# A change to a kernel

A Trainium2 kernel in raw Bass. Each change is traced through the code before it is run; then its result is given, and at the end why.

## The inputs

From the reference program:

~~~python
D_MODEL = 1024
BATCH = 1
SEQ = 512
DEPTH = 1
RWKV_HEADS = 8
RWKV_HEAD_DIM = 64
RWKV_WIDTH = RWKV_HEADS * RWKV_HEAD_DIM
DECAY_LORA = 32
ICLR_LORA = 32
VRES_LORA = 32
GATE_LORA = 96
SGU_GROUPS = 4
SGU_WIDTH = 256
SGU_CHUNK = 128
CONV_WIDTH = 256
CONV_KERNEL = 31
N_BRANCHES = 3
OFF_R = 0
OFF_K = OFF_R + RWKV_WIDTH
OFF_V = OFF_K + RWKV_WIDTH
OFF_WL = OFF_V + RWKV_WIDTH
OFF_AL = OFF_WL + DECAY_LORA
OFF_GL = OFF_AL + ICLR_LORA
RWKV_COLS = OFF_GL + GATE_LORA
OFF_SGU = RWKV_COLS
OFF_CONV = OFF_SGU + 2 * SGU_WIDTH
OFF_GATE = OFF_CONV + 2 * CONV_WIDTH
IN_COLS = OFF_GATE + N_BRANCHES * D_MODEL
OFF_VRES = IN_COLS
N_EXPERTS = 32
N_GROUPS = 4
EXPERTS_PER_GROUP = N_EXPERTS // N_GROUPS
TOP_K = 2
D_EXPERT = 512
EXPERT_BLOCK = 256
ALPHA = (2 * DEPTH) ** 0.25
BETA = (8 * DEPTH) ** -0.25
LN_EPS = 1e-5
GN_EPS = 64e-5
kernel_name = 'hybrid_rwkv7_sgu_conformer_grouped_moe'
~~~

The reference program's inputs, by name, type and shape:

~~~text
x: float32 [1, 512, 1024]
w_in_first: float32 [1024, 5792]
w_in_rest: float32 [0, 1024, 5824]
rwkv_mu: float32 [1, 1696]
rwkv_mu_vres: float32 [0, 32]
rwkv_w0: float32 [1, 512]
rwkv_w_up: float32 [1, 32, 512]
rwkv_a0: float32 [1, 512]
rwkv_a_up: float32 [1, 32, 512]
rwkv_g_up: float32 [1, 96, 512]
rwkv_v0: float32 [0, 512]
rwkv_v_up: float32 [0, 32, 512]
rwkv_k_k: float32 [1, 512]
rwkv_k_a: float32 [1, 512]
rwkv_r_k: float32 [1, 8, 64]
rwkv_gn_g: float32 [1, 512]
rwkv_gn_b: float32 [1, 512]
rwkv_w_o: float32 [1, 512, 1024]
sgu_ln_g: float32 [1, 256]
sgu_ln_b: float32 [1, 256]
sgu_w: float32 [1, 4, 128, 128]
sgu_b: float32 [1, 4, 128]
sgu_w_o: float32 [1, 256, 1024]
conv_dw: float32 [1, 31, 256]
conv_db: float32 [1, 256]
conv_ln_g: float32 [1, 256]
conv_ln_b: float32 [1, 256]
conv_w_o: float32 [1, 256, 1024]
w_out: float32 [1, 1024, 1024]
ln1_g: float32 [1, 1024]
ln1_b: float32 [1, 1024]
router_w: float32 [1024, 32]
router_b: float32 [32]
moe_w_gate: float32 [1, 32, 1024, 512]
moe_w_up: float32 [1, 32, 1024, 512]
moe_w_down: float32 [1, 32, 512, 1024]
ln2_g: float32 [1, 1024]
ln2_b: float32 [1, 1024]
~~~

## The kernel

This version passes the check below. Parts that the changes do not touch are left out, as marked.

~~~python
from contextlib import ExitStack
import numpy as np
import concourse.bass as bass
from concourse import mybir
F32 = mybir.dt.float32
I32 = mybir.dt.int32
U32 = mybir.dt.uint32
ALU = mybir.AluOpType
ACT = mybir.ActivationFunctionType
AX_X = mybir.AxisListType.X
ADD, SUB, MUL, MAX = ALU.add, ALU.subtract, ALU.mult, ALU.max
P = 128
T, D = 512, 1024
KT = D // P
TT = T // P
HD = 64
RW = 512
HP = RW // P
LORA_W, LORA_A, LORA_G = 32, 32, 96
SGU = 256
CONV, TAPS = 256, 31
OFF_WL = 3 * RW
OFF_GL = OFF_WL + LORA_W + LORA_A
OFF_SGU = OFF_GL + LORA_G
OFF_CONV = OFF_SGU + 2 * SGU
OFF_GATE = OFF_CONV + 2 * CONV
ALPHA = 2 ** 0.25
LN_EPS, GN_EPS = 1e-5, 64e-5
DECAY_SCALE = float(np.exp(-0.5))
N_EXP, GROUPS, TOPK, FE = 32, 4, 2, 512
PER_GROUP = N_EXP // GROUPS
SLOTS = 64
MORE = T * TOPK // SLOTS - 1
PASSES = N_EXP + MORE + 1
GU = KT * 2 * FE
WD = FE // P * D
CHUNK = 2 * 2 * FE
NCH = (GU + WD) // CHUNK
BIG = 1e30
MU, W0, A0, KK_, KA_, RK_, GNG, GNB, CDB, CLG, CLB, CDW = 0, 14, 18, 22, 26, 30, 34, 38, 42, 44, 46, 48
N_PAR = CDW + 2 * TAPS
CONSTS = {}
def constant_table():
# ... lines 44 to 46 left out
    blocks = {
# ... lines 48 to 63 left out
        "multiples": SLOTS * np.arange(1, T // SLOTS)[None, :] + np.zeros((P, 1)),
        "half": np.arange(P)[:, None] // SLOTS,
    }
    at, parts = 0, []
    for name, b in blocks.items():
        CONSTS[name] = (at, b.shape[1])
        at += b.shape[1]
        parts.append(b.astype(np.float32))
    return np.ascontiguousarray(np.concatenate(parts, 1))
TABLE = constant_table()
FILL = {"prep": 13, "turned": 2, "scores": 5, "solve": 1, "chain": 1, "y": 3, "var": 0}
EARLY_FILL = {"v_norm": 8, "conv_sum": 8, "conv_sq": 4, "conv_norm": 12}
CHUNKS = T // HD
GATE_TILES, EARLY = 3 * D // P, 4
PAIR_GATES = (GATE_TILES - EARLY) // HP
FILL["var"] = PAIR_GATES * KT - sum(v * {"chain": CHUNKS - 1, "solve": 7}.get(k, 1) for k, v in FILL.items())
assert FILL["var"] >= 0 and sum(EARLY_FILL.values()) == EARLY * KT and (GATE_TILES - EARLY) % HP == 0
def column_tiles():
    tiles = [(OFF_CONV + P * i, P) for i in range(4)]
    tiles += [(OFF_SGU + SGU + P * i, P) for i in range(2)]
    tiles += [(OFF_SGU + P * i, P) for i in range(2)]
    tiles += [(OFF_WL, LORA_W + LORA_A), (OFF_GL, LORA_G)]
    tiles += [(OFF_GATE + P * g, P) for g in range(EARLY)]
    g = EARLY
    for hp in range(HP):
        tiles += [(RW * n + P * hp, P) for n in range(3)]
        tiles += [(OFF_GATE + P * (g + i), P) for i in range(PAIR_GATES)]
        g += PAIR_GATES
    return tiles
TILES = column_tiles()
RING = 4
V_TILES = (4, 5)
def phase_after(tile):
    if tile < 4:
        return tile + 1
    if tile < 6:
        return 8
    return tile + 3
class Gates:
    def __init__(self):
        self.done = 0
    def step(self, n):
        first = self.done
        self.done += n
        return range(first, self.done)
def phase_of_gate(g):
    if g < EARLY:
        return 12 + g
    pair, n = divmod(g - EARLY, PAIR_GATES)
    return 12 + EARLY + (3 + PAIR_GATES) * pair + 3 + n
def program(nc, x_tok, xT, w_in, par, table, lora, rows, sgu_b, sgu_wT, w_o, w_out, router_w, zeros, w_gu, w_down, out):
    with ExitStack() as ctx:
        def sb(name, shape, dt=F32):
            return ctx.enter_context(nc.sbuf_tensor(name, shape, dt))
        def sem(name):
            return ctx.enter_context(nc.semaphore(name))
        const = sb("const", [P, TABLE.shape[1]])
        par_sb = sb("par_sb", [P, N_PAR + 8])
        late_sb = sb("late_sb", [P, 2 * RW + 2 * T])
        lora_sb = late_sb[:, 0:2 * RW].rearrange("p (i n) -> p i n", i=2)
        xT_sb = sb("xT_sb", [P, KT, T])
        ring = sb("ring", [P, RING, KT, P])
        gates = sb("gates", [P, GATE_TILES, T])
        branches = sb("branches", [P, HP + 4, T])
        rwkv_out, sgu_out, conv_out = branches[:, 0:HP, :], branches[:, HP:HP + 2, :], branches[:, HP + 2:, :]
        raw = sb("raw", [P, 2, T + 1])
        wl_al, gl = late_sb[:, 2 * RW:2 * RW + T], late_sb[:, 2 * RW + T:2 * RW + 2 * T]
        ARENA = 23100
        arena = sb("arena", [P, ARENA])
        pass_sb = sb("pass_sb", [P, T + FE // 2])
        proj = ctx.enter_context(nc.psum_tensor("proj", [P, 2, T], F32))
        bank = ctx.enter_context(nc.psum_tensor("bank", [P, 6, T], F32))
        def C(name):
            at, n = CONSTS[name]
            return const[:, at:at + n]
        def par_col(c):
            return par_sb[:, c:c + 1]
        CLG_S, GNG_S, EPS_CONV, EPS_GN = N_PAR, N_PAR + 2, N_PAR + 6, N_PAR + 7
        class Cut:
            def __init__(self, base):
                self.at = base
            def __call__(self, n, **split):
                v = arena[:, self.at:self.at + n]
                self.at += n
                assert self.at <= ARENA, self.at
                return v.rearrange(split["r"], **split["k"]) if split else v
        cut = Cut(0)
        conv_val = cut(2 * T, r="p (i t) -> p i t", k=dict(i=2))
        conv_gate = cut(2 * T, r="p (i t) -> p i t", k=dict(i=2))
        PADDED = T + TAPS - 1
        conv_in = cut(2 * PADDED, r="p (i t) -> p i t", k=dict(i=2))
        conv_acc = cut(2 * T, r="p (i t) -> p i t", k=dict(i=2))
        conv_sq = cut(2 * T, r="p (i t) -> p i t", k=dict(i=2))
# ... lines 157 to 167 left out
        r_, k_ = cut(T), cut(T)
        iclr, decay = cut(T), cut(T)
        kk, sq = cut(T), cut(T)
        v_, cum, kh, inv, norm, kkn = (cut(T) for _ in range(6))
# ... lines 172 to 175 left out
        KS, VS = (slice(0, HD), slice(HD, P)), (slice(HD, P), slice(0, HD))
        def per_chunk(n):
            return cut(8 * n, r="p (h j n) -> p h j n", k=dict(h=2, j=TT))
        X0, Y0, Y1, Y2 = (per_chunk(P) for _ in range(4))
        V, AK = (per_chunk(HD) for _ in range(2))
        BR, KR = (per_chunk(P) for _ in range(2))
        L16, L16T, LX, ZT = (per_chunk(HD) for _ in range(4))
        E, ET = (arena[:, at:at + T].rearrange("p (h j n) -> p h j n", h=2, j=TT) for at in (8 * T, 10 * T))
# ... lines 184 to 190 left out
        wo_sb = cut(8 * D, r="p (k n) -> p k n", k=dict(k=8))
        routing_at = cut.at
        mtmp = cut(3 * T, r="p (i t) -> p i t", k=dict(i=3))
        xT_flat = xT_sb[:, :, :].rearrange("p k t -> p (k t)")
        x1 = ring[:, :, :, :].rearrange("p s k c -> p s (k c)")
        ln_rows = xT_flat[:, 0:2 * D].rearrange("p (i d) -> p i d", i=2)
        x1T = xT_flat[:, 2 * D:2 * D + 2 * KT * P].rearrange("p (b k t) -> p b k t", b=2, k=KT)
        SETS = 4
        gates_flat = gates[:, :, :].rearrange("p g t -> p (g t)")
        homes = [gates_flat, arena[:, 0:GU + WD], arena[:, GU + WD:GU + WD + 5 * CHUNK], late_sb[:, :],
                 ring[:, :, :, :].rearrange("p s k c -> p s (k c)").rearrange("p s n -> p (s n)"), xT_flat,
                 branches[:, :, :].rearrange("p k t -> p (k t)")]
        pieces = [h[:, n * CHUNK:(n + 1) * CHUNK] for h, k in zip(homes, (6, 6, 5, 1, 2, 2, 2)) for n in range(k)]
# ... lines 204 to 215 left out
        at = CONSTS["ident"][0] + P
# ... lines 217 to 225 left out
        def late(where, flat, n):
            at = place[where]
            place[where] += n
            return flat[:, at:at + n]
# ... lines 230 to 242 left out
        idx_tab, row_tab, idx_now, row_now, more_i, extra_i, first_i = (
            late("raw", raw_flat, n).bitcast(I32) for n in (PASSES, PASSES, 1, 1, 1, N_EXP, N_EXP))
        warm = late("raw", raw_flat, 2)
        assert place["raw"] <= 2 * (T + 1)
        x1_dram = nc.dram_tensor("x1_rows", (T * 2, D // 2), F32).ap()
        y_dram = nc.dram_tensor("y_rows", (T * TOPK * 2, D // 2), F32).ap()
        s_x = [sem(f"xT_in{n}") for n in range(KT // 2)]
        s_const, s_par, s_small, s_lnrows, s_sgub = map(sem, ["const_in", "par_in", "sgu_par_in", "ln_rows_in", "sgu_bias_in"])
        s_win = [sem(f"ring_in{i}") for i in range(RING)]
        s_proj = sem("proj_done")
        s_projfree = sem("proj_read")
        s_rawfree = sem("raw_read")
        s_dve = sem("dve_seq")
        s_pool = sem("pool_seq")
        s_masked = sem("sgu_w_masked")
        s_convin, s_pads = sem("conv_in_ready"), sem("pads_zeroed")
        s_scaled = sem("gains_scaled")
        s_convacc, s_convsum, s_convsq, s_convvar, s_convn = map(sem, ["conv_acc", "conv_sum", "conv_sq", "conv_var", "conv_norm"])
# ... lines 261 to 264 left out
        s_norm, s_yroot, s_lnvar, s_lnroot = map(sem, ["kk_norm", "y_deviation", "ln_variance", "ln_deviation"])
        s_lora_in = sem("lora_in")
        s_lora, s_th = sem("lora_shifted"), sem("lora_activated")
        s_z, s_iclr, s_decay = map(sem, ["z_in_psum", "iclr_ready", "decay_ready"])
        s_sq, s_ss, s_pr, s_bs, s_ch = map(sem, ["kk_squared", "kk_norm_psum", "rk_product", "bonus_psum", "channels_ready"])
        s_v = sem("v_ready")
# ... lines 271 to 295 left out
        @block.sync
        def _(sp):
            wv = w_in.rearrange("(k p) c -> p k c", p=P)
            for k in range(0, KT, 2):
                sp.dma_start(xT_sb[:, k:k + 2, :], xT[:, k:k + 2, :]).then_inc(s_x[k // 2], 16)
                for n in range(2):
                    sp.dma_start(ring[:, n, k:k + 2, :], wv[:, k:k + 2, TILES[n][0]:TILES[n][0] + P]).then_inc(s_x[k // 2], 16)
            for n, (c0, w) in enumerate(TILES):
                if n < 2:
                    continue
                if n >= RING:
                    sp.wait_ge(s_proj, phase_after(n - RING))
                sp.dma_start(ring[:, n % RING, :, 0:w], wv[:, :, c0:c0 + w]).then_inc(s_win[n % RING], 16)
                if n == RING - 1:
                    sp.dma_start(const[:, :], table).then_inc(s_const, 16)
                    sp.dma_start(lora_sb[:, :, :], lora).then_inc(s_lora_in, 16)
            sp.wait_ge(s_dm, 20 * HP)
            for i in range(2):
                sp.dma_start(wo_sb[:, :, T * i:T * i + T], w_o.rearrange("(k p) n -> p k n", p=P)[:, :, T * i:T * i + T]).then_inc(s_wo[i], 16)
            sp.wait_ge(s_out, HP)
            sp.dma_start(rw_sb[:, :, :], router_w.rearrange("(k p) e -> p k e", p=P)).then_inc(s_rw, 16)
            sp.dma_start(rb_sb[:, :], rows[:, 2 * SGU + 4 * D:].partition_broadcast(P).rearrange("p a e -> p (a e)")).then_inc(s_rw, 16)
            sp.dma_start(wout_sb, w_out.rearrange("(k p) n -> p k n", p=P)).then_inc(s_wout, 16)
            sp.wait_ge(s_proj, phase_after(len(TILES) - 1))
            sp.dma_start(x1, x_tok.rearrange("(c p) d -> p c d", p=P)).then_inc(s_xtok, 16)
            sp.dma_start(ln_rows, rows[:, 2 * SGU:2 * SGU + 2 * D].partition_broadcast(P).rearrange("p a (i d) -> p (a i) d", i=2)).then_inc(s_lnrows, 16)
            def chunk_src(e, c):
                n = c * CHUNK
                return w_gu[e, :, n:n + CHUNK] if n < GU else w_down[e, :, n - GU:n - GU + CHUNK]
            def load(b, c, e):
                sp.dma_start(w_chunk[b][c], chunk_src(e, c)).then_inc(s_w[b][c], 16)
# ... lines 327 to 350 left out
            def reload(e, b, used):
                for c in range(NCH):
                    sp.wait_ge(s_used, used + c + 2)
                    n = c * CHUNK
                    src = w_gu[bass.ds(e, 1), :, n:n + CHUNK] if n < GU else w_down[bass.ds(e, 1), :, n - GU:n - GU + CHUNK]
                    sp.dma_start(w_chunk[b][c], src.rearrange("a p n -> (a p) n")).then_inc(s_w[b][c], 16)
# ... lines 357 to 375 left out
        def _(pool):
# ... lines 377 to 379 left out
            for g in range(4):
                pool.dma_start(sgu_bias[HD * (g % 2):HD * (g % 2) + HD, g // 2, :],
                               sgu_b[g:g + 1, :].partition_broadcast(HD).rearrange("p a q -> p (a q)")).then_inc(s_sgub, 16)
            pool.memset(conv_in[:, :, 0:TAPS - 1], 0.0).then_inc(s_pads, 1)
            pool.memset(raw[:, :, 0:1], 0.0).then_inc(s_pads, 1)
            pool.wait_ge(s_small, 32)
            pool.affine_select(out=sgu_w, in_=sgu_w, compare_op=ALU.is_ge, fill=0.0, base=0,
# ... lines 387 to 420 left out
            def gather(p):
                pool.tensor_copy(idx_now[:, 0:1], idx_tab[:, bass.ds(p, 1)]).then_inc(s_idx, 1)
                pool.wait_ge(s_idx, p + 1)
                pool.sem_inc(s_begun, 1)
                pool.indirect_dma_start(xe, None, x1_dram, bass.IndirectOffsetOnAxis(ap=idx_now[:, 0:1], axis=0),
                                        bounds_check=last_half_row, oob_is_err=False).then_inc(s_xe, 16)
            def next_tokens(p):
                pool.wait_ge(s_xe, p * 16 + 16)
                pool.wait_ge(s_xeTp, p + 1)
                gather(p + 1)
            def scatter(p):
                pool.tensor_copy(row_now[:, 0:1], row_tab[:, bass.ds(p, 1)]).then_inc(s_row, 1)
                pool.wait_ge(s_row, p + 1)
                pool.wait_ge(s_ye, p + 2)
                pool.sem_inc(s_begun, 1)
                pool.indirect_dma_start(y_dram, bass.IndirectOffsetOnAxis(ap=row_now[:, 0:1], axis=0), y_e, None,
                                        bounds_check=last_row, oob_is_err=False).then_inc(s_yst, 16)
            def one_pass(p):
                next_tokens(p + 2)
                pool.wait_ge(s_yst, p * 16 + 16)
                scatter(p + 1)
            gather(0)
            next_tokens(0)
            next_tokens(1)
            scatter(0)
            with pool.Fori(0, N_EXP - 2) as i:
                one_pass(i)
            pool.wait_ge(s_more, 1)
            more = pool.value_load(more_i[0:1, 0:1], min_val=0, max_val=MORE)
            with pool.If(more > 0):
                with pool.Fori(0, more) as i:
                    one_pass(i + (N_EXP - 2))
            pool.wait_ge(s_yst, more * 16 + 16 * (N_EXP - 1))
            scatter(more + (N_EXP - 1))
            pool.wait_ge(s_xe, more * 16 + 16 * (N_EXP + 1))
        @block.scalar
        def _(act):
            act.dma_start(par_sb[:, 0:N_PAR], par).then_inc(s_par, 16)
            state_ = {"phase": 0, "raw": 0, "seq": 0}
            def take(out, func, rows_=P, **kw):
                ph = state_["phase"]
                act.wait_ge(s_proj, ph + 1)
                n = SGU if 4 <= ph < 8 else T
                act.activation(out, proj[0:rows_, ph % 2, 0:n], func, **kw).then_inc(s_projfree, 1)
                state_["phase"] += 1
            def take_raw(rows_=P):
                n = state_["raw"]
                if n == 0:
                    act.wait_ge(s_pads, 2)
                if n >= 2:
                    act.wait_ge(s_rawfree, n - 1)
                ph = state_["phase"]
                act.wait_ge(s_proj, ph + 1)
                act.activation(raw[0:rows_, n % 2, 1:T + 1], proj[0:rows_, ph % 2, :], ACT.Copy).then_inc(s_projfree, 1)
                state_["phase"] += 1
                state_["raw"] += 1
            for i in range(2):
                take(conv_val[:, i, :], ACT.Copy)
            for i in range(2):
                take(conv_gate[:, i, :], ACT.Sigmoid)
            for c in range(TT):
                take(sgu_v[:, c, :], ACT.Gelu)
            for i in range(2):
                take(sgu_u[:, i, :], ACT.Gelu)
            take_raw(LORA_W + LORA_A)
            take_raw(LORA_G)
            gate = Gates()
            def evac_gates(n):
                for mm in gate.step(n):
                    if mm % KT == KT - 1:
                        g = mm // KT
                        assert state_["phase"] == phase_of_gate(g)
                        take(gates[:, g, :], ACT.Sigmoid)
            act.wait_ge(s_vstat, 1)
            act.activation(sgu_rs, sgu_rs, ACT.Sqrt).then_inc(s_vroot, 1)
            evac_gates(EARLY_FILL["v_norm"])
            act.wait_ge(s_lora, 2)
            act.activation(wl_al[0:LORA_W, :], wl_al[0:LORA_W, :], ACT.Tanh).then_inc(s_th, 1)
            act.activation(gl[0:LORA_G, :], gl[0:LORA_G, :], ACT.Sigmoid).then_inc(s_th, 1)
            evac_gates(EARLY_FILL["conv_sum"])
            evac_gates(EARLY_FILL["conv_sq"])
            act.wait_ge(s_scaled, 1)
            act.wait_ge(s_convvar, 1)
            act.activation(conv_rs, bank[:, 1, :], ACT.Sqrt, bias=par_col(EPS_CONV)).then_inc(s_convroot, 1)
            for i in range(2):
                act.wait_ge(s_convn, i + 1)
                act.wait_ge(s_scaled, 1)
                act.activation(conv_out[:, i, :], conv_sq[:, i, :], ACT.Silu, bias=par_col(CLB + i),
                               scale=par_col(CLG_S + i)).then_inc(s_convout, 1)
            evac_gates(EARLY_FILL["conv_norm"])
            act.wait_ge(s_early, 1)
            for hp in range(HP):
                take_raw()
                take_raw()
                act.wait_ge(s_z, hp + 1)
                act.activation(decay, bank[:, 0, :], ACT.Sigmoid, bias=par_col(W0 + hp)).then_inc(s_decay, 1)
                act.activation(iclr, bank[:, 1, :], ACT.Sigmoid, bias=par_col(A0 + hp)).then_inc(s_iclr, 1)
                act.wait_ge(s_cumlog, hp + 1)
                act.activation(cum, inv, ACT.Exp, scale=-DECAY_SCALE)
                act.activation(inv, inv, ACT.Exp, scale=DECAY_SCALE).then_inc(s_cum, 1)
                take_raw()
                act.wait_ge(s_ss, hp + 1)
                act.activation(norm, bank[:, 2, :], ACT.Sqrt).then_inc(s_norm, 1)
                evac_gates(FILL["prep"])
                act.wait_ge(s_tr, 4 * hp + 1)
                for h in range(2):
                    act.activation(X0[:, h, :, KS[h]],
                                   bank[:, 2, :].rearrange("p (j c) -> p j c", j=TT)[:, :, h * HD:(h + 1) * HD],
                                   ACT.Copy).then_inc(s_tma, 1)
                act.wait_ge(s_tr, 4 * hp + 2)
                act.activation(V, bank[:, 5, :].rearrange("p (j h n) -> p h j n", j=TT, h=2), ACT.Copy).then_inc(s_tma, 1)
                evac_gates(FILL["turned"])
                evac_gates(FILL["scores"])
                def out(stage, *copies):
                    for g in range(2):
                        act.wait_ge(s_dm, 20 * hp + 2 * (stage - 1) + g + 1)
                        for dst, b in copies:
                            d = dst(g)
                            n = d.shape[-1]
                            ins = act.activation(d, bank[:, 3 * g + b, 0:TT * n].rearrange("p (j n) -> p j n", j=TT), ACT.Copy)
                        ins.then_inc(s_da, 1)
                out(1, (lambda g: E[:, g], 0))
# ... lines 543 to 555 left out
                act.wait_ge(s_var, hp + 1)
                act.activation(yrs, bank[:, 1, :], ACT.Sqrt, bias=par_col(EPS_GN)).then_inc(s_yroot, 1)
                evac_gates(FILL["var"])
            for c in range(TT + 1):
# ... lines 560 to 562 left out
                if c:
                    act.wait_ge(s_x1Tp, c)
                    b = 2 * ((c - 1) % 2)
                    act.activation(x1T[:, (c - 1) % 2, :, :], bank[:, b:b + 2, :].rearrange("p b (k t) -> p (b k) t", k=4), ACT.Copy).then_inc(s_x1T, 1)
                    act.dma_start(x1_dram.rearrange("(t h) d -> t (h d)", h=2)[(c - 1) * P:c * P, :], x1[:, c - 1, :]).then_inc(s_x1st, 16)
            act.wait_ge(s_scp, 1)
            act.activation(scores[:, :, :], bank[:, 4, 0:TT * N_EXP].rearrange("p (c e) -> p c e", c=TT), ACT.Sigmoid).then_inc(s_score, 1)
            act.wait_ge(s_tab, 1)
            act.sem_inc(s_ye, 1)
            def one_pass(p):
                act.activation(warm[:, 1:2], warm[:, 0:1], ACT.Silu)
                act.wait_ge(s_hp, p + 1)
                act.activation(h_silu, bank[:, 0, 0:FE // 2], ACT.Silu).then_inc(s_silu, 1)
                act.wait_ge(s_yp, p + 2)
            def store_ready(p):
                act.activation(y_e, bank[:, 1, :], ACT.Copy, scale=gate_tab[:, bass.ds(p, 1)]).then_inc(s_ye, 1)
            def later_pass(p):
                one_pass(p + 1)
                act.wait_ge(s_yst, p * 16 + 16)
                store_ready(p + 1)
# ... lines 583 to 586 left out
            act.wait_ge(s_more, 1)
            more = act.value_load(more_i[0:1, 0:1], min_val=0, max_val=MORE)
            with act.If(more > 0):
                with act.Fori(0, more) as i:
                    later_pass(i + (N_EXP - 1))
            for c in range(TT):
                act.wait_ge(s_lnvar2, c + 1)
                act.activation(ln_rs[:, c:c + 1], ln_rs[:, c:c + 1], ACT.Sqrt).then_inc(s_lnroot2, 1)
        @block.vector
        def _(dve):
            seq = {"n": 0, "raw": 0}
            def then(ins):
                seq["n"] += 1
                ins.then_inc(s_dve, 1)
                dve.wait_ge(s_dve, seq["n"])
            dve.wait_ge(s_par, 16)
            dve.tensor_scalar(par_sb[:, CLG_S:CLG_S + 2], par_sb[:, CLG:CLG + 2], CONV ** 0.5, None, MUL)
            dve.memset(par_sb[:, EPS_CONV:EPS_CONV + 1], CONV * LN_EPS)
            dve.memset(par_sb[:, EPS_GN:EPS_GN + 1], HD * GN_EPS)
            dve.tensor_scalar(par_sb[:, GNG_S:GNG_S + 4], par_sb[:, GNG:GNG + 4], HD ** 0.5, None, MUL).then_inc(s_scaled, 1)
            dve.wait_ge(s_scaled, 1)
            dve.wait_ge(s_projfree, 4)
            dve.wait_ge(s_pads, 2)
            for i in range(2):
                dve.tensor_tensor(conv_in[:, i, TAPS - 1:PADDED], conv_val[:, i, :], conv_gate[:, i, :], MUL).then_inc(s_convin, 1)
            dve.wait_ge(s_convin, 2)
            for tap in range(TAPS):
                for i in range(2):
                    src, w = conv_in[:, i, tap:tap + T], par_col(CDW + TAPS * i + tap)
                    if tap >= 1:
                        dve.wait_ge(s_convacc, 2 * tap + i - 1)
                    if tap == 0:
                        ins = dve.tensor_scalar(conv_acc[:, i, :], src, w, par_col(CDB + i), MUL, ADD)
                    else:
                        ins = dve.scalar_tensor_tensor(conv_acc[:, i, :], src, w, conv_acc[:, i, :], MUL, ADD)
                    ins.then_inc(s_convacc, 1)
            def shift(dst, mu, rows_=P, done=None):
                n = seq["raw"]
                seq["raw"] += 1
                ph = 10 + n if n < 2 else 12 + EARLY + (3 + PAIR_GATES) * ((n - 2) // 3) + (n - 2) % 3
                dve.wait_ge(s_projfree, ph + 1)
                now, before = raw[0:rows_, n % 2, 1:T + 1], raw[0:rows_, n % 2, 0:T]
                then(dve.tensor_tensor(dst, before, now, SUB))
                dve.scalar_tensor_tensor(dst, dst, par_sb[0:rows_, MU + mu:MU + mu + 1], now, MUL, ADD).then_inc(s_rawfree, 1)
            dve.wait_ge(s_projfree, 8)
            for c in range(TT):
                ins = dve.bn_stats(sgu_stat[:, c, :], sgu_v[:, c, :])
            then(ins)
            for c in range(TT):
                ins = dve.bn_aggr(sgu_mv[:, c, :], sgu_stat[:, c, :])
            then(ins)
            dve.tensor_scalar(sgu_rs, sgu_mv[:, :, 1], LN_EPS, None, ADD).then_inc(s_vstat, 1)
            dve.wait_ge(s_vroot, 1)
            then(dve.reciprocal(sgu_rs, sgu_rs))
            for c in range(TT):
                ins = dve.tensor_scalar(sgu_v[:, c, :], sgu_v[:, c, :], sgu_mv[:, c, 0:1], sgu_rs[:, c:c + 1], SUB, MUL)
            then(ins)
            dve.wait_ge(s_small, 32)
            then(dve.tensor_tensor(sgu_v, sgu_v, sgu_ln[:, 0:1, :].broadcast_to([P, TT, SGU]), MUL))
            dve.tensor_tensor(sgu_v, sgu_v, sgu_ln[:, 1:2, :].broadcast_to([P, TT, SGU]), ADD).then_inc(s_vln, 1)
            shift(wl_al[0:LORA_W + LORA_A, :], 12, LORA_W + LORA_A)
            shift(gl[0:LORA_G, :], 13, LORA_G)
            dve.wait_ge(s_rawfree, 2)
            dve.sem_inc(s_lora, 2)
            dve.wait_ge(s_convsum, 1)
            for i in range(2):
                ins = dve.scalar_tensor_tensor(conv_acc[:, i, :], bank[:, 0, :], -1.0 / CONV, conv_acc[:, i, :], MUL, ADD)
            then(ins)
            for i in range(2):
                dve.tensor_tensor(conv_sq[:, i, :], conv_acc[:, i, :], conv_acc[:, i, :], MUL).then_inc(s_convsq, 1)
            dve.wait_ge(s_convroot, 1)
            then(dve.reciprocal(conv_rs, conv_rs))
            for i in range(2):
                dve.tensor_tensor(conv_sq[:, i, :], conv_acc[:, i, :], conv_rs, MUL).then_inc(s_convn, 1)
            dve.wait_ge(s_mix, 1)
            dve.wait_ge(s_sgub, 64)
            dve.wait_ge(s_projfree, 10)
            for i in range(2):
                ins = dve.tensor_tensor(sgu_mix[:, i, :].rearrange("p (c q) -> p c q", c=TT),
# ... lines 666 to 675 left out
            for hp in range(HP):
                shift(r_, 0 + hp)
                shift(k_, 4 + hp)
                dve.wait_ge(s_rawfree, 2 + 3 * hp + 2)
                then(dve.tensor_scalar(kk, k_, par_col(KK_ + hp), None, MUL))
                dve.tensor_tensor(sq, kk, kk, MUL).then_inc(s_sq, 1)
                dve.wait_ge(s_decay, hp + 1)
                dve.tensor_tensor_scan(inv, carry, decay, 0.0, MUL, ADD).then_inc(s_cumlog, 1)
                dve.wait_ge(s_iclr, hp + 1)
                then(dve.tensor_scalar(kh, iclr, 1.0, par_col(KA_ + hp), SUB, MUL))
                then(dve.scalar_tensor_tensor(kh, kh, 1.0, k_, ADD, MUL))
                dve.scalar_tensor_tensor(kkn, r_, par_col(RK_ + hp), kh, MUL, MUL).then_inc(s_pr, 1)
                shift(v_, 8 + hp)
                dve.wait_ge(s_norm, hp + 1)
                then(dve.tensor_scalar(norm, norm, 1e-12, None, MAX))
# ... lines 691 to 697 left out
                for h in range(2):
                    dve.tensor_tensor(ar[KS[h], 1 + h, :], r_[KS[h], :], cum[KS[h], :], MUL)
                then(dve.tensor_tensor(norm, iclr, inv, MUL))
                dve.scalar_tensor_tensor(bT, kkn, -1.0, norm, MUL, MUL)
                then(dve.tensor_tensor(kT, kh, inv, MUL))
                end = cum.rearrange(chunked, c=CHUNKS)[:, :, HD - 1:HD].broadcast_to([P, CHUNKS, HD])
                dve.tensor_tensor(bH.rearrange(chunked, c=CHUNKS), bT.rearrange(chunked, c=CHUNKS), end, MUL)
                dve.tensor_tensor(kH.rearrange(chunked, c=CHUNKS), kT.rearrange(chunked, c=CHUNKS), end, MUL)
                dve.wait_ge(s_rawfree, 2 + 3 * hp + 3)
                dve.tensor_tensor(bonus, bank[:, 3, :], v_, MUL).then_inc(s_ch, 1)
                for n, dst in enumerate((BR, KR)):
                    dve.wait_ge(s_tr, 4 * hp + 3 + n)
                    dve.tensor_copy(dst[:, :, :, 0:HD], bank[:, 3 + n, :].rearrange("p (j h n) -> p h j n", j=TT, h=2)).then_inc(s_tmd, 1)
                dve.wait_ge(s_sc, hp + 1)
                def mask(name, n=P):
                    at = CONSTS[name][0]
                    return const[:, at:at + n].unsqueeze(1).broadcast_to([P, 2 * TT, n])
                def both(t):
                    return t.rearrange("p h j n -> p (h j) n")
# ... lines 717 to 729 left out
                def stage(n, f):
                    for g in range(2):
                        dve.wait_ge(s_dm, 20 * hp + 2 * (n - 1) + g + 1)
                        f(g, lambda b, n=P: bank[:, 3 * g + b, 0:TT * n].rearrange("p (j n) -> p j n", j=TT)).then_inc(s_dd, 1)
                def grow(g, b):
                    return dve.tensor_tensor(ZT[:, g], ZT[:, g], b(2, HD), ADD)
# ... lines 736 to 746 left out
                def maps(n, g, dst, own):
                    src = bank[:, 3 * g + 1:3 * g + 3, :].rearrange("p c (j w n) -> p w j c n", j=TT, w=2)[:, n]
                    return dve.tensor_tensor(dst[:, g].rearrange("p j (c n) -> p j c n", c=2), src, own.rearrange("p (j c n) -> p j c n", j=TT, c=2), ADD)
# ... lines 750 to 765 left out
            for m in range(KT):
                dve.wait_ge(s_mm3, m + 1)
                if m == 0:
                    dve.wait_ge(s_projfree, phase_of_gate(GATE_TILES - 1) + 1)
                if m:
                    dve.wait_ge(s_merged, m)
# ... lines 772 to 775 left out
            for c in range(TT):
                for i in range(2):
                    n = 2 * c + i
                    dve.wait_ge(s_mx, n + 1)
                    part = x1[:, c, T * i:T * i + T]
                    dve.scalar_tensor_tensor(part, part, ALPHA, proj[:, n % 2, :], MUL, ADD).then_inc(s_pre, 1)
                dve.wait_ge(s_pre, 2 * c + 2)
                for i in range(2):
# ... lines 784 to 794 left out
            def bc(name, shape, n=None):
                v = C(name) if n is None else C(name)[:, 0:n]
                return v.unsqueeze(1).broadcast_to([P, shape, n or CONSTS[name][1]])
            NG = TT * GROUPS
# ... lines 799 to 817 left out
            GATE_, RANK, QUOT, BASE, PASS_, LEFT, TMP, ROW = range(2, 10)
# ... lines 819 to 829 left out
            KC = TOPK * TT
            row_base = small[:, 0, 4:5]
            dve.tensor_scalar(row_base, C("half"), 8.0 * T, None, ADD)
# ... lines 833 to 839 left out
            def picked(dst, row):
                then(dve.tensor_tensor(work, hot_f, row, MUL))
                then(dve.tensor_reduce(small[:, dst, :], work, AX_X, ADD))
# ... lines 843 to 858 left out
            EXTRA, INCL, FIRST, ZERO = range(4)
            NM = T // SLOTS - 1
# ... lines 861 to 875 left out
            def over_passes(v):
                return v.unsqueeze(2).broadcast_to([P, KC, PASSES])
# ... lines 878 to 887 left out
            dve.tensor_scalar(row_tab[:, :], tab[:, 1, :], 2.0, row_base, MUL, ADD)
            dve.tensor_scalar(idx_tab[:, :], tab[:, 0, :], C("half"), 4.0 * T, ADD, ADD).then_inc(s_tab, 1)
            dve.tensor_copy(more_i[:, :], count[:, INCL, N_EXP - 1:N_EXP]).then_inc(s_more, 1)
            def one_pass(p, tokens_only=False):
                dve.wait_ge(s_hp, p + 1)
                dve.wait_ge(s_silu, p + 1)
                dve.tensor_tensor(h_e, h_silu, bank[:, 0, FE // 2:FE], MUL).then_inc(s_h, 1)
                turned(p + 1)
                dve.wait_ge(s_hTp, p + 1)
                dve.tensor_copy(hT, bank[:, 3, 0:FE // 2].rearrange("p (c s) -> p c s", c=2)).then_inc(s_hT, 1)
            def turned(p):
                dve.wait_ge(s_xeTp, p + 1)
                dve.tensor_copy(xeT, bank[:, 2, :].rearrange("p (c s) -> p c s", c=4)).then_inc(s_xeT, 1)
# ... lines 901 to 913 left out
            def variance(c):
                dve.wait_ge(s_upper[c], 16)
                then(dve.tensor_tensor(x1_back[:, c, :], x1_back[:, c, :], y_upper[:, c, :], ADD))
                for i in range(2):
                    ins = dve.bn_stats(ln_stat[:, c, 6 * i:6 * i + 6], x1_back[:, c, T * i:T * i + T])
                then(ins)
                then(dve.bn_aggr(ln_mv[:, c, :], ln_stat[:, c, :]))
                dve.tensor_scalar(ln_rs[:, c:c + 1], ln_mv[:, c, 1:2], LN_EPS, None, ADD).then_inc(s_lnvar2, 1)
            def normed(c):
                dve.wait_ge(s_lnroot2, c + 1)
                then(dve.reciprocal(ln_rs[:, c:c + 1], ln_rs[:, c:c + 1]))
                then(dve.scalar_tensor_tensor(x1_back[:, c, :], x1_back[:, c, :], ln_mv[:, c, 0:1], ln2_rows[:, 0, :], SUB, MUL))
                dve.scalar_tensor_tensor(x1_back[:, c, :], x1_back[:, c, :], ln_rs[:, c:c + 1], ln2_rows[:, 1, :], MUL, ADD).then_inc(s_x2[c], 1)
            dve.wait_ge(s_lnback, 16)
# ... lines 928 to 933 left out
        def _(pe):
            st = {"phase": 0, "tile": 0}
            def open_phase():
                ph = st["phase"]
                st["phase"] += 1
                if ph >= 2:
                    pe.wait_ge(s_projfree, ph - 1)
                return ph % 2
            def tile_in():
                n = st["tile"]
                st["tile"] += 1
                pe.wait_ge(s_win[n % RING], 16 * (n // RING + (n % RING >= 2)))
                return n % RING
            def channels(w=P):
                slot, b = tile_in(), open_phase()
                for k in range(KT):
                    ins = pe.matmul(proj[0:w, b, :], ring[:, slot, k, 0:w], xT_sb[:, k, :], start=(k == 0), stop=(k == KT - 1))
                ins.then_inc(s_proj, 1)
            for k in range(KT):
                if k % 2 == 0:
                    pe.wait_ge(s_x[k // 2], 48)
                for b in range(2):
                    ins = pe.matmul(proj[:, b, :], ring[:, b, k, :], xT_sb[:, k, :], start=(k == 0), stop=(k == KT - 1))
                    if k == KT - 1:
                        ins.then_inc(s_proj, 1)
            st["phase"], st["tile"] = 2, 2
            for _ in range(2):
                channels()
            slot = tile_in()
            tile_in()
            for c in range(TT):
                b = open_phase()
                for k in range(KT):
                    ins = pe.matmul(proj[:, b, 0:SGU], xT_sb[:, k, c * P:(c + 1) * P],
                                    ring[:, slot:slot + 2, k, :], start=(k == 0), stop=(k == KT - 1))
                ins.then_inc(s_proj, 1)
            for _ in range(2):
                channels()
            channels(LORA_W + LORA_A)
            channels(LORA_G)
            gate = Gates()
            gate_at = {}
            def fill(n):
                for mm in gate.step(n):
                    k = mm % KT
                    if k == 0:
                        gate_at["slot"], gate_at["bank"] = tile_in(), open_phase()
                    ins = pe.matmul(proj[:, gate_at["bank"], :], ring[:, gate_at["slot"], k, :], xT_sb[:, k, :],
                                    start=(k == 0), stop=(k == KT - 1))
                    if k == KT - 1:
                        ins.then_inc(s_proj, 1)
            fill(EARLY_FILL["v_norm"])
            pe.wait_ge(s_vln, 1)
            pe.wait_ge(s_masked, 1)
            for i in range(2):
                for c in range(TT):
                    for at in range(2):
                        g = 2 * i + at
                        ins = pe.matmul(bank[HD * at:HD * at + HD, 2 + i, c * P:(c + 1) * P], sgu_v[:, c, g * HD:(g + 1) * HD],
                                        sgu_w[:, g, :], start=True, stop=True)
            ins.then_inc(s_mix, 1)
            fill(EARLY_FILL["conv_sum"])
# ... lines 996 to 999 left out
            ins.then_inc(s_convsum, 1)
            fill(EARLY_FILL["conv_sq"])
            pe.wait_ge(s_convsq, 2)
            for i in range(2):
                ins = pe.matmul(bank[:, 1, :], C("ones"), conv_sq[:, i, :], start=(i == 0), stop=(i == 1))
            ins.then_inc(s_convvar, 1)
            fill(EARLY_FILL["conv_norm"])
            for hp in range(HP):
                ch = slice(P * hp, P * hp + P)
                channels()
                channels()
                if hp == 0:
                    pe.wait_ge(s_early, 1)
                    pe.wait_ge(s_convn, 2)
                    pe.wait_ge(s_th, 2)
                    pe.wait_ge(s_lora_in, 16)
                else:
                    pe.wait_ge(s_out, hp)
                pe.matmul(bank[:, 0, :], lora_sb[0:LORA_W, 0, ch], wl_al[0:LORA_W, :], start=True, stop=True)
                pe.matmul(bank[:, 1, :], lora_sb[LORA_W:LORA_W + LORA_A, 0, ch], wl_al[LORA_W:LORA_W + LORA_A, :],
                          start=True, stop=True).then_inc(s_z, 1)
                channels()
                pe.wait_ge(s_sq, hp + 1)
                pe.matmul(bank[:, 2, :], C("head_ones"), sq, start=True, stop=True).then_inc(s_ss, 1)
                pe.wait_ge(s_pr, hp + 1)
                pe.matmul(bank[:, 3, :], C("head_ones"), kkn, start=True, stop=True).then_inc(s_bs, 1)
                fill(FILL["prep"])
                pe.wait_ge(s_ch, hp + 1)
                for b, src in ((2, ar[:, 0, :]), (5, v_), (3, bH), (4, kH)):
                    for j in range(TT):
                        part = src[:, j * P:(j + 1) * P]
                        if b == 5:
                            ins = pe.matmul(bank[:, b, j * P:(j + 1) * P], part, C("centre"), start=True, stop=True)
                        else:
                            ins = pe.transpose(bank[:, b, j * P:(j + 1) * P], part, C("ident"))
                    ins.then_inc(s_tr, 1)
# ... lines 1036 to 1039 left out
                for j in range(TT):
                    for banks, lhs in (((0, 1), bT), ((2, 5), kT)):
                        for h, c in quarters:
                            t = slice(j * P + HD * c, j * P + HD * c + HD)
                            pe.matmul(bank[HD * c:HD * c + HD, banks[h], j * P:(j + 1) * P], lhs[KS[h], t],
                                      ar[KS[h], 0:2 + h:1 + h, t], start=True, stop=True)
                    for h, c in quarters:
                        t = slice(j * P + HD * c, j * P + HD * c + HD)
                        ins = pe.matmul(bank[HD * c:HD * c + HD, 3 + h, j * P:j * P + HD], ar[KS[h], 0, t], bT[KS[h], t], start=True, stop=True)
                ins.then_inc(s_sc, 1)
                fill(FILL["scores"])
                def stage(acts, dves, products, more=0):
                    for g in range(2):
# ... lines 1053 to 1056 left out
                        for b, lhsT, rhs in products(g):
                            n = rhs.shape[-1]
                            for j in range(TT):
                                for t in KS:
                                    ins = pe.matmul(bank[t, 3 * g + b, j * n:j * n + n], lhsT[t, j, :], rhs[t, j, :], start=True, stop=True)
                        ins.then_inc(s_dm, 1)
                    fill(more)
# ... lines 1064 to 1068 left out
                for g in range(2):
                    pe.wait_ge(s_da, 10 * hp + 2 + g + 1)
                    pe.wait_ge(s_dd, 18 * hp + 2 + g + 1)
                    for j in range(TT):
                        for c in range(2):
                            t = slice(HD * c, HD * c + HD)
                            pe.matmul(bank[t, 3 * g + 1, j * HD:j * HD + HD], AK[t, g, j, :], V[t, g, j, :], start=True, stop=True)
                    for j in range(TT):
                        for t in KS:
                            ins = pe.matmul(bank[t, 3 * g + 2, j * HD:j * HD + HD], L16[t, g, j, :], ZT[t, g, j, :], start=True, stop=True)
                    ins.then_inc(s_dm, 1)
                fill(more)
# ... lines 1081 to 1097 left out
                for c in range(CHUNKS - 1):
                    for h in range(2):
# ... lines 1100 to 1103 left out
                        pe.matmul(bank[KS[h], 0, HD * (c % 2):HD * (c % 2) + HD], gh[:, h, c // 2, HD * (c % 2):HD * (c % 2) + HD],
                                  state[:, c, h, :], start=True, stop=True).then_inc(s_cm, 1)
                    fill(FILL["chain"])
                pe.wait_ge(s_ce, 2 * (CHUNKS - 1) * (hp + 1))
# ... lines 1108 to 1115 left out
                pe.wait_ge(s_yc, hp + 1)
                pe.matmul(bank[:, 1, :], C("head_ones"), ysq, start=True, stop=True).then_inc(s_var, 1)
                fill(FILL["var"])
            for m in range(KT):
# ... lines 1120 to 1131 left out
            def mix(c):
                for i in range(2):
                    n = 2 * c + i
                    if n >= 2:
                        pe.wait_ge(s_pre, n - 1)
                    for k in range(KT):
                        if n == 0:
                            pe.wait_ge(s_merged, k + 1)
                        ins = pe.matmul(proj[:, n % 2, :], merged[:, k, c * P:(c + 1) * P], wout_sb[:, k, T * i:T * i + T],
                                        start=(k == 0), stop=(k == KT - 1))
                    ins.then_inc(s_mx, 1)
            def turn_x1(c):
                pe.wait_ge(s_x1, c + 1)
                if c >= 2:
                    pe.wait_ge(s_x1T, c - 1)
                for k in range(KT):
                    ins = pe.transpose(bank[:, 2 * (c % 2) + k // 4, P * (k % 4):P * (k % 4) + P], x1[:, c, k * P:(k + 1) * P], C("ident"))
                ins.then_inc(s_x1Tp, 1)
            def router(c):
                pe.wait_ge(s_x1T, c + 1)
                for k in range(KT):
                    ins = pe.matmul(bank[:, 4, c * N_EXP:(c + 1) * N_EXP], x1T[:, c % 2, k, :], rw_sb[:, k, :],
                                    start=(k == 0), stop=(k == KT - 1))
                if c == TT - 1:
                    ins.then_inc(s_scp, 1)
            pe.wait_ge(s_wout, 16)
            pe.wait_ge(s_projfree, st["phase"])
            mix(0)
            pe.wait_ge(s_m3, KT)
# ... lines 1161 to 1169 left out
            for n in range(TT + 1, 1, -1):
                pe.matmul(bank[:, 5, (TT + 1 - n) * N_EXP:(TT + 1) * N_EXP], C("ones"), chosen[:, 0:n, :], start=(n == TT + 1), stop=False)
            pe.matmul(bank[:, 5, 0:TT * N_EXP], C("earlier"), chosen[:, 1:, :], start=False, stop=True).then_inc(s_rank, 1)
            for n in range(TOPK * TT):
                if n % 2 == 0:
# ... lines 1175 to 1180 left out
            def turn(p):
                pe.wait_ge(s_xe, p * 16 + 16)
                pe.wait_ge(s_xeT, p)
                for c in range(4):
                    ins = pe.transpose(bank[:, 2, c * P:(c + 1) * P], xe[:, c * P:(c + 1) * P], C("ident"))
                ins.then_inc(s_xeTp, 1)
# ... lines 1187 to 1221 left out
            def expert(e, b, loads):
                extra = pe.value_load(extra_i[0:1, bass.ds(e, 1)], min_val=0, max_val=MORE)
                first = pe.value_load(first_i[0:1, bass.ds(e, 1)], min_val=0, max_val=PASSES - 2)
                pe.wait_ge(s_yp, first + 1)
                pe.sem_inc(s_used, 1)
                with pe.If(extra > 0):
                    with pe.Fori(0, extra) as n:
                        one_pass(first + n, b, loads, False)
                one_pass(first + extra, b, loads, True)
# ... lines 1231 to 1233 left out
def tiles_of(v):
    return v.reshape(-1, P).T
def kernel(**inputs):
# ... lines 1237 to 1239 left out
    mu = a["rwkv_mu"][0]
    cols = [tiles_of(mu[0:3 * RW])]
    for at, n in ((OFF_WL, LORA_W + LORA_A), (OFF_GL, LORA_G)):
# ... lines 1243 to 1249 left out
    lora = np.zeros((P, 2, RW), np.float32)
# ... lines 1251 to 1273 left out
    for name, v in arrays.items():
        arrays[name] = v = np.ascontiguousarray(v)
        aps.append(nc.dram_tensor(name, v.shape, mybir.dt.from_np(v.dtype), kind="ExternalInput").ap())
    out = nc.dram_tensor("out", (T, D), F32, kind="ExternalOutput").ap()
# ... lines 1278 to 1281 left out
~~~

## The check

Each version is built for the chip and then run in the instruction-level simulator with its race detector on. The run must end, and the outputs must be finite and agree with the reference within bounds. A version can fail by a data race, a semaphore race, a deadlock, NaN or inf, wrong values, a read of memory that it has not written, or a refusal by the build. The simulator fills memory that was never written with NaN and refuses most reads of bytes that still belong to an earlier tile.

## Change 1, to the kernel above

~~~diff
--- before.py
+++ after.py
@@ -118,7 +118,7 @@
         def sem(name):
             return ctx.enter_context(nc.semaphore(name))
         const = sb("const", [P, TABLE.shape[1]])
-        par_sb = sb("par_sb", [P, N_PAR + 8])
+        par_sb = sb("par_sb", [P, N_PAR + 10])
         late_sb = sb("late_sb", [P, 2 * RW + 2 * T])
         lora_sb = late_sb[:, 0:2 * RW].rearrange("p (i n) -> p i n", i=2)
         xT_sb = sb("xT_sb", [P, KT, T])
@@ -138,7 +138,8 @@
             return const[:, at:at + n]
         def par_col(c):
             return par_sb[:, c:c + 1]
-        CLG_S, GNG_S, EPS_CONV, EPS_GN = N_PAR, N_PAR + 2, N_PAR + 6, N_PAR + 7
+        CLG_S, GNG_S, EPS_CONV, EPS_GN, MU_LATE = N_PAR, N_PAR + 2, N_PAR + 6, N_PAR + 7, N_PAR + 8
+        WL, HALF = (slice(0, LORA_W + LORA_A), slice(P // 2, P // 2 + LORA_W + LORA_A)), T // 2
         class Cut:
             def __init__(self, base):
                 self.at = base
@@ -308,7 +309,9 @@
                 sp.dma_start(ring[:, n % RING, :, 0:w], wv[:, :, c0:c0 + w]).then_inc(s_win[n % RING], 16)
                 if n == RING - 1:
                     sp.dma_start(const[:, :], table).then_inc(s_const, 16)
-                    sp.dma_start(lora_sb[:, :, :], lora).then_inc(s_lora_in, 16)
+                    for half in WL:
+                        sp.dma_start(lora_sb[half, 0, :], lora[0:LORA_W + LORA_A, 0, :]).then_inc(s_lora_in, 16)
+                    sp.dma_start(lora_sb[:, 1, :], lora[:, 1, :]).then_inc(s_lora_in, 16)
             sp.wait_ge(s_dm, 20 * HP)
             for i in range(2):
                 sp.dma_start(wo_sb[:, :, T * i:T * i + T], w_o.rearrange("(k p) n -> p k n", p=P)[:, :, T * i:T * i + T]).then_inc(s_wo[i], 16)
@@ -456,6 +459,7 @@
         @block.scalar
         def _(act):
             act.dma_start(par_sb[:, 0:N_PAR], par).then_inc(s_par, 16)
+            act.dma_start(par_sb[WL[1], MU_LATE:MU_LATE + 2], par[WL[0], MU + 12:MU + 14]).then_inc(s_par, 16)
             state_ = {"phase": 0, "raw": 0, "seq": 0}
             def take(out, func, rows_=P, **kw):
                 ph = state_["phase"]
@@ -482,7 +486,13 @@
                 take(sgu_v[:, c, :], ACT.Gelu)
             for i in range(2):
                 take(sgu_u[:, i, :], ACT.Gelu)
-            take_raw(LORA_W + LORA_A)
+            act.wait_ge(s_pads, 2)
+            ph = state_["phase"]
+            act.wait_ge(s_proj, ph + 1)
+            act.activation(raw[WL[0], 0, 1:HALF + 1], proj[WL[0], ph % 2, 0:HALF], ACT.Copy)
+            act.activation(raw[WL[1], 0, 1:HALF + 2], proj[WL[1], ph % 2, 0:HALF + 1], ACT.Copy).then_inc(s_projfree, 1)
+            state_["phase"] += 1
+            state_["raw"] += 1
             take_raw(LORA_G)
             gate = Gates()
             def evac_gates(n):
@@ -495,7 +505,10 @@
             act.activation(sgu_rs, sgu_rs, ACT.Sqrt).then_inc(s_vroot, 1)
             evac_gates(EARLY_FILL["v_norm"])
             act.wait_ge(s_lora, 2)
-            act.activation(wl_al[0:LORA_W, :], wl_al[0:LORA_W, :], ACT.Tanh).then_inc(s_th, 1)
+            for half in WL:
+                wl = wl_al[half.start:half.start + LORA_W, 0:HALF]
+                ins = act.activation(wl, wl, ACT.Tanh)
+            ins.then_inc(s_th, 1)
             act.activation(gl[0:LORA_G, :], gl[0:LORA_G, :], ACT.Sigmoid).then_inc(s_th, 1)
             evac_gates(EARLY_FILL["conv_sum"])
             evac_gates(EARLY_FILL["conv_sq"])
@@ -599,7 +612,7 @@
                 seq["n"] += 1
                 ins.then_inc(s_dve, 1)
                 dve.wait_ge(s_dve, seq["n"])
-            dve.wait_ge(s_par, 16)
+            dve.wait_ge(s_par, 32)
             dve.tensor_scalar(par_sb[:, CLG_S:CLG_S + 2], par_sb[:, CLG:CLG + 2], CONV ** 0.5, None, MUL)
             dve.memset(par_sb[:, EPS_CONV:EPS_CONV + 1], CONV * LN_EPS)
             dve.memset(par_sb[:, EPS_GN:EPS_GN + 1], HD * GN_EPS)
@@ -644,7 +657,15 @@
             dve.wait_ge(s_small, 32)
             then(dve.tensor_tensor(sgu_v, sgu_v, sgu_ln[:, 0:1, :].broadcast_to([P, TT, SGU]), MUL))
             dve.tensor_tensor(sgu_v, sgu_v, sgu_ln[:, 1:2, :].broadcast_to([P, TT, SGU]), ADD).then_inc(s_vln, 1)
-            shift(wl_al[0:LORA_W + LORA_A, :], 12, LORA_W + LORA_A)
+            seq["raw"] += 1
+            dve.wait_ge(s_projfree, 11)
+            for at, half in enumerate(WL):
+                ins = dve.tensor_tensor(wl_al[half, 0:HALF], raw[half, 0, at:at + HALF], raw[half, 0, at + 1:at + 1 + HALF], SUB)
+            then(ins)
+            for at, (half, mu) in enumerate(zip(WL, (MU + 12, MU_LATE))):
+                ins = dve.scalar_tensor_tensor(wl_al[half, 0:HALF], wl_al[half, 0:HALF], par_sb[half, mu:mu + 1],
+                                               raw[half, 0, at + 1:at + 1 + HALF], MUL, ADD)
+            ins.then_inc(s_rawfree, 1)
             shift(gl[0:LORA_G, :], 13, LORA_G)
             dve.wait_ge(s_rawfree, 2)
             dve.sem_inc(s_lora, 2)
@@ -969,7 +990,12 @@
                 ins.then_inc(s_proj, 1)
             for _ in range(2):
                 channels()
-            channels(LORA_W + LORA_A)
+            slot, b = tile_in(), open_phase()
+            for k in range(KT):
+                for half, t0 in zip(WL, (0, HALF - 1)):
+                    ins = pe.matmul(proj[half, b, 0:T // 2 + (t0 > 0)], ring[:, slot, k, 0:LORA_W + LORA_A],
+                                    xT_sb[:, k, t0:HALF * (1 + (t0 > 0))], start=(k == 0), stop=(k == KT - 1))
+            ins.then_inc(s_proj, 1)
             channels(LORA_G)
             gate = Gates()
             gate_at = {}
@@ -1012,12 +1038,13 @@
                     pe.wait_ge(s_early, 1)
                     pe.wait_ge(s_convn, 2)
                     pe.wait_ge(s_th, 2)
-                    pe.wait_ge(s_lora_in, 16)
+                    pe.wait_ge(s_lora_in, 48)
                 else:
                     pe.wait_ge(s_out, hp)
-                pe.matmul(bank[:, 0, :], lora_sb[0:LORA_W, 0, ch], wl_al[0:LORA_W, :], start=True, stop=True)
-                pe.matmul(bank[:, 1, :], lora_sb[LORA_W:LORA_W + LORA_A, 0, ch], wl_al[LORA_W:LORA_W + LORA_A, :],
-                          start=True, stop=True).then_inc(s_z, 1)
+                for at, half in enumerate(WL):
+                    for b, up in enumerate((slice(half.start, half.start + LORA_W), slice(half.start + LORA_W, half.stop))):
+                        ins = pe.matmul(bank[:, b, HALF * at:HALF * at + HALF], lora_sb[up, 0, ch], wl_al[up, 0:HALF], start=True, stop=True)
+                ins.then_inc(s_z, 1)
                 channels()
                 pe.wait_ge(s_sq, hp + 1)
                 pe.matmul(bank[:, 2, :], C("head_ones"), sq, start=True, stop=True).then_inc(s_ss, 1)
~~~

### Trace

1. Hunks in order.
- `par_sb` grows by two columns, 8 bytes per partition.
- New names: `MU_LATE = N_PAR + 8`, `WL = (0:64, 64:128)`, `HALF = 256`.
- The `lora` load becomes three DMAs. Rows 0:64 of slab 0 go to both partition halves, then slab 1 is loaded; `s_lora_in` totals 48.
- A second DMA on the scalar queue fills `par_sb[64:128, MU_LATE:MU_LATE+2]`; `s_par` totals 32.
- `take_raw(64)` is replaced by two activations into `raw` slot 0.
- Tanh runs on partitions 0:32 and 64:96, 256 columns each.
- The vector wait on `s_par` becomes 32.
- The first `shift` is written out in halves.
- The low-rank projection becomes two column-tiled accumulation groups in one `proj` bank.
- The `s_lora_in` wait becomes 48, and the two up-projection matmuls into banks 0 and 1 become four.

2. Parameters. Does `MU_LATE` hold the right mix? The old call `shift(..., 12, ...)` read `par_sb[0:64, MU + 12]`. The new DMA copies `par[0:64, 12:14]`, so column `N_PAR+8` on partitions 64:128 receives that same column, and `N_PAR+9` is the last column of the widened tensor. The first DMA writes columns 0:N_PAR and the vector writes N_PAR to N_PAR+7, so nothing overlaps. `dve.wait_ge(s_par, 32)` equals both full increments, so neither DMA can be outstanding when it passes.

3. Low-rank weights. The two slab-0 loads write disjoint partitions and the third writes slab 1. The printed reader waits with `pe.wait_ge(s_lora_in, 48)`, the total of all three, so partial counts from different DMAs cannot satisfy it. Partitions 64:96 then hold the decay rows and 96:128 the iclr rows, a copy of 0:64. Lines 1036 to 1039, 1243 to 1249 and 1251 to 1273 are left out; no verdict rests on them.

4. Projection. For k=0, half 0 has t0=0: output `proj[0:64, b, 0:256]`, moving `xT_sb[:, 0, 0:256]`. Half 1 has t0=255: output `proj[64:128, b, 0:257]`, moving columns 255:512, which is 257 columns. Shapes agree at k=0, k=4 and k=7.
Two accumulation groups are open in one bank; does the second `start=True` clear the first? The Trainium skill's PSUM page limits the clearing to the quadrants written, and these are quadrants 0-1 and 2-3. Both use all 128 contraction rows, so they are different column tiles with the same row span, which that page permits in one bank. The last matmul increments `s_proj`, and matmuls finish in program order.

5. Phase and ring accounting. `tile_in()` and `open_phase()` run once each, as `channels` did, and one `s_proj` increment follows. `TILES[8]` is 64 wide and `ring[:, slot, k, 0:64]` reads exactly that. On the scalar side phase and raw each advance by one, with one `s_projfree` increment on the second activation. ScalarE is FIFO, so the first activation precedes it. Phase 10 still gives `dve.wait_ge(s_projfree, 11)`.

6. The shift by one token. Half 0 writes `raw[0:64, 0, 1:257]` with tokens 0 to 255; column 0 is zeroed and `s_pads` 2 is still awaited. Half 1 writes `raw[64:128, 0, 1:258]` with tokens 255 to 511. On the vector, at=0 reads before 0:256 and now 1:257; at=1 reads before 1:257 and now 2:258. The first late pair is token 255 against 256 and the last is 510 against 511. All are written columns.
Both tensor inputs start on the same quadrant in each instruction. The subtractions are followed by `then(ins)`, so the second pair reads completed data. `s_rawfree` rises once, after the second product; slot 0 is reused by raw tile 2 only after `s_rawfree` 1.

7. Activation. `dve.wait_ge(s_rawfree, 2)` still precedes `sem_inc(s_lora, 2)`, and scalar waits for 2. Tanh covers decay rows 0:32 and 64:96; iclr rows 32:64 and 96:128 stay linear as before. The second tanh increments `s_th`, the gate sigmoid again, and the PE waits for 2. The values reaching the up-projection are correct.

8. Up-projection, hp=0, ch=0:128. The four matmuls in issue order are:
- at=0, b=0: rows 0:32 → `bank[:, 0, 0:256]`.
- at=0, b=1: rows 32:64 → `bank[:, 1, 0:256]`.
- at=1, b=0: rows 64:96 → `bank[:, 0, 256:512]`.
- at=1, b=1: rows 96:128 → `bank[:, 1, 256:512]`.
Operand starts 0, 32, 64 and 96 are the tile positions the skill names. Each `start=True` clears only written bits, not data, and no group accumulates, so the second write does not damage the first half's values.

9. May the first and third run at the same time? They occupy row tiles 0 and 64, both with 128 output columns, and write bank 0 in all four quadrants. The Trainium skill's TensorE page says matmuls on distinct row groups run concurrently, starting about 4 ns apart; issuing in order does not separate their writes. Its PSUM page says different row tiles may not access the same bank at once, that software must order them, and that disjoint columns do not help: the collision is per bank and quadrant. Nothing waits between the four; the only increment is `ins.then_inc(s_z, 1)` after the last. Matmuls two and four meet the same way in bank 1, on row tiles 32 and 96.

10. Does the intervening matmul separate them? It is on row tile 32 and bank 1, so it occupies neither conflicting resource; with 256 columns streaming per matmul, a start a few nanoseconds later still overlaps. The old pair used row tile 0 for bank 0 and row tile 32 for bank 1, one row tile per bank. The printed score products likewise keep a bank per head (`banks[h]`, `3 + h`), and the stage products put each row tile in its own output partitions. The new loop is the one printed place where two row tiles share a bank and quadrant with no wait between them.

11. Middle and last pairs: hp=2 and hp=3 wait `s_out` 2 and 3, then issue the same four matmuls. Consumers wait `s_z` hp+1, which orders readers after all four but not the four among themselves.

12. Weighing. Parameters, shift, projection and semaphore counts close. The remaining fault is the unordered pair of row-tile writes into bank 0, repeated in bank 1, first reached at hp=0. The values would be right if writes were serial, so wrong numbers rank below a reported conflict. The uncertainty is whether the check models row tiles as concurrent. The forecast is a PSUM bank conflict.

Verdict before the run: it fails with a data race (chance of passing: 37 in 100).

### Result

The version failed with a data race.

~~~text
PsumBankConflict: PSUM bank conflict (core 0): PE WRITE(bank) and the earlier PE WRITE(bank) both use PSUM bank 2, partitions 0-31, and nothing orders them: the earlier instruction is PE instruction #173 and engine PE is only synchronized with PE instructions through #156. PSUM collision: two Tensor Engine matmuls from different row tiles (stationary operands at SBUF partitions 0 and 64, tiling mode 32x128) write the same PSUM bank quadrant (partitions 0-127 and 0-127) without ordering. The PE array runs different row tiles of one tiling mode concurrently; on trn2 this is NRT error 1004 (PSUM_COLLISION) at 4 or more fp32 columns per matmul and silently wrong sums at 1-2 columns.
Prior Instruction I-2447 :  PE Matmult wait:S[lora_in]>=48 out=[dt.float32@bank_set:[[3072, 128], [1, 256]]] in=[dt.float32@late_sb_set+1024:[[2048, 32], [1, 256]], dt.float32@late_sb_set:[[2048, 32], [1, 128]]] start_tensor_calc=True stop_tensor_calc=True tile_size=(32, 128) tile_position=(0, 0) 
Current Instruction I-2449 :  PE Matmult out=[dt.float32@bank_set+256:[[3072, 128], [1, 256]]] in=[dt.float32@late_sb_set+132096:[[2048, 32], [1, 256]], dt.float32@late_sb_set+131072:[[2048, 32], [1, 128]]] start_tensor_calc=True stop_tensor_calc=True tile_size=(32, 128) tile_position=(64, 0) 
~~~

## Trying a fix

Step 9 already found this: I-2447 is the `at=0, b=0` matmul on row tile 0, I-2449 the `at=1, b=0` one on row tile 64, both in `bank` 0. A repair can make the second pair wait for the first pair's completion.

~~~diff
--- before.py
+++ after.py
@@ -268,4 +268,5 @@
         s_lora, s_th = sem("lora_shifted"), sem("lora_activated")
         s_z, s_iclr, s_decay = map(sem, ["z_in_psum", "iclr_ready", "decay_ready"])
+        s_zhalf = sem("z_half_in_psum")
         s_sq, s_ss, s_pr, s_bs, s_ch = map(sem, ["kk_squared", "kk_norm_psum", "rk_product", "bonus_psum", "channels_ready"])
         s_v = sem("v_ready")
@@ -1045,4 +1046,7 @@
                     for b, up in enumerate((slice(half.start, half.start + LORA_W), slice(half.start + LORA_W, half.stop))):
                         ins = pe.matmul(bank[:, b, HALF * at:HALF * at + HALF], lora_sb[up, 0, ch], wl_al[up, 0:HALF], start=True, stop=True)
+                    if at == 0:
+                        ins.then_inc(s_zhalf, 1)
+                        pe.wait_ge(s_zhalf, hp + 1)
                 ins.then_inc(s_z, 1)
                 channels()
~~~

The second matmul of each first pair raises `s_zhalf`, and matmuls finish in order, so the wait for `hp + 1` orders both row tiles 64 and 96 after 0 and 32. One increment per `hp` matches the count, and `s_z` keeps its meaning. The wait needs only work already issued, so it cannot deadlock. The remaining risks are one more semaphore and a later fault in the halved shift or weights that this message hid; both look small. Chance of passing: 88 in 100.

The patched version passed the check.

The run confirms that one wait per `hp` on `s_zhalf` satisfies the check, and that no later fault was hidden; the patched version was not run on a chip. The patch cures the fault: the completed first pair now precedes row tiles 64 and 96, in banks 0 and 1 alike. It gives up any overlap between the two token halves of the up-projection. The overlap inside each pair and the split projection and shift stay.

## Why change 1 failed

The deciding rule is in the Trainium skill's PSUM and TensorE pages: row tiles run concurrently and may not write one bank's quadrant at once, so software must order them, and disjoint columns do not help. Before the change, row tile 0 had bank 0 and row tile 32 had bank 1. A chip would be harmed: the skill gives error 1004 at four or more fp32 columns. This kernel on a chip was not run.

The trace in hindsight. The forecast was right, and step 9 decided it. Steps 9 and 10 hold.

The result settles the doubt in step 12, whether the check models row tiles as concurrent: it does. The twin pair in bank 1, rows 32 and 96, is not named by the message, since the run stopped at the first; by the same rule it conflicts too. Step 3 named left-out lines, but the finding did not rest on them.

To carry over. When a small-contraction matmul is split so that operands start at further partition offsets (0, 32, 64, 96), list the row tile and PSUM bank of each output: two row tiles of one tiling mode writing one bank's quadrant need an order between them, even with disjoint columns.
